# A change to a kernel

A Trainium2 kernel in Tile. Each change is traced through the code before it is run; then its result is given, and at the end why.

## The inputs

From the reference program:

~~~python
D_MODEL = 2048
BATCH = 1
SEQ = 256
DEPTH = 1
HY_WIDTH = D_MODEL // 2
ATT_WIDTH = D_MODEL - HY_WIDTH
HY_ORDER = 2
HY_SHORT = 3
HY_EMB = 33
HY_BANDS = (HY_EMB - 1) // 2
HY_FFN = 64
HY_DIRS = 2
HY_TARGET = 1e-2
HY_FAST_DECAY = 0.3
HY_SLOW_DECAY = 1.5
HEAD_DIM = 128
N_HEADS = ATT_WIDTH // HEAD_DIM
N_KV_HEADS = 2
Q_PER_KV = N_HEADS // N_KV_HEADS
KV_WIDTH = N_KV_HEADS * HEAD_DIM
ROPE_THETA = 10000.0
ROPE_AXIS_DIM = HEAD_DIM // 2
GRID_W = 64
Q_BLOCK = 128
IN_WIDTH = (HY_ORDER + 1) * HY_WIDTH + ATT_WIDTH + 2 * KV_WIDTH
N_EXPERTS = 16
EXPERT_FF = 1536
CAPACITY_FACTOR = 2
NORM_EPS = 1e-6
DN_ALPHA = (2 * DEPTH) ** 0.25
DN_BETA = (8 * DEPTH) ** -0.25
kernel_name = "hymba_hyena_gqa_axial_ec_moe_deepnorm"
~~~

The reference program's inputs, by name, type and shape:

~~~text
x: float32 [1, 256, 2048]
w_in: float32 [2048, 4608]
b_in: float32 [4608]
hy_conv_w: float32 [3, 3072]
hy_conv_b: float32 [3072]
hy_ffn_w1: float32 [33, 64]
hy_ffn_b1: float32 [64]
hy_sin_f1: float32 [64]
hy_ffn_w2: float32 [64, 64]
hy_ffn_b2: float32 [64]
hy_sin_f2: float32 [64]
hy_ffn_w3: float32 [64, 4096]
hy_decay: float32 [2, 2, 1024]
hy_skip: float32 [2, 1024]
q_norm: float32 [128]
k_norm: float32 [128]
g_hy: float32 [1024]
g_attn: float32 [1024]
w_out: float32 [2048, 2048]
ln1_g: float32 [2048]
ln1_b: float32 [2048]
w_router: float32 [2048, 16]
b_router: float32 [16]
w_gate: float32 [16, 2048, 1536]
w_up: float32 [16, 2048, 1536]
w_down: float32 [16, 1536, 2048]
ln2_g: float32 [2048]
ln2_b: float32 [2048]
~~~

## The kernel

This version passes the check below. Parts that the changes do not touch are left out, as marked.

~~~python
import math
from contextlib import ExitStack
import numpy as np
import concourse.bass as bass
import concourse.tile as tile
from concourse import mybir
F32 = mybir.dt.float32
FR = mybir.dt.float32r
AF = mybir.ActivationFunctionType
ALU = mybir.AluOpType
AX = mybir.AxisListType
D = 2048
L = 256
KD = D // 128
HW = 1024
NCT = HW // 128
NH = 8
E = 16
FF = 1536
CAP = 32
EPS = 1e-6
ALPHA = 2.0 ** 0.25
SLOT = 3072
# ... lines 24 to 29 stand in the diff
    tau = i + 0.5
    k = np.stack([i, 255 - i])
    th = 2.0 * math.pi * (k + 0.5) / 512.0
    ang = tau[:, None, None] * th[None]
    cf, sf = np.cos(ang), np.sin(ang)
    l = 2 * i[:, None] + np.arange(2)[None]
    al = l[:, :, None] * th[0][None, None]
    fc, fs = np.cos(al), np.sin(al)
    ic = np.cos(ang).transpose(2, 1, 0) / 256.0
    si = np.sin(ang).transpose(2, 1, 0) / 256.0
    f4 = np.float32
    inv = f4(1.0) / (f4(10000.0) ** (np.arange(0, 64, 2, dtype=f4) / f4(64)))
    tok = np.arange(L)
    rang = np.concatenate([(tok // 64).astype(f4)[:, None] * inv, (tok % 64).astype(f4)[:, None] * inv], 1)
    rc, rs = np.cos(rang), np.sin(rang)
    rc2 = np.concatenate([rc, rc], 1).reshape(2, 128, 128).transpose(1, 0, 2)
# ... lines 46 to 52 stand in the diff
    emb = np.concatenate([t[:, None], np.cos(f * w), -np.sin(f * w)], 1).astype(f4)
    embt = emb[l.T.reshape(-1)].T
    sel = np.zeros((128, 16), f4)
    for g in range(4):
        sel[32 * g + np.arange(16), np.arange(16)] = 1.0
    base = np.concatenate([np.eye(128, dtype=f4), sel, np.tile(np.arange(1, 33, dtype=f4), (128, 1)),
                           np.ones((128, 1), f4)], 1)
    return np.ascontiguousarray(mix), np.ascontiguousarray(embt), np.ascontiguousarray(base)
def layout(i):
# ... lines 62 to 68 left out
    dei = np.concatenate([np.arange(0, 128, 2), np.arange(1, 128, 2)])
    cols = []
    qo, ko, vo = 3 * HW, 3 * HW + 1024, 3 * HW + 1280
    cols += [ko + dei, ko + 128 + dei, vo + np.arange(128), vo + 128 + np.arange(128)]
# ... lines 73 to 79 stand in the diff
    hp = np.zeros((128, NCT, 18), np.float32)
    for j in range(3):
        s = slice(j * HW, (j + 1) * HW)
        hp[:, :, 5 * j] = n["b_in"][s].reshape(NCT, 128).T
# ... lines 84 to 90 left out
    wr = np.zeros((128, KD, 32), np.float32)
    wr[:, :, :E] = n["w_router"].reshape(KD, 128, E).transpose(1, 0, 2)
    o["par"] = c(np.concatenate([ln(n["ln1_g"]), ln(n["ln1_b"]), wr.reshape(128, -1),
                                 np.broadcast_to(n["b_router"], (128, E)), n["g_attn"].reshape(NH, 128).T,
                                 hp.reshape(128, -1)], 1))
    nrm = []
# ... lines 97 to 113 stand in the diff
         "w_gate", "w_up", "w_down", "rows"]
# ... lines 115 to 141 stand in the diff
    par = per.tile([128, 712], F32, name="par")
    ident = base[:, 0:128]
    sel = base[:, 128:144]
    iota = base[:, 144:176]
    ones = base[:, 176:177]
    g1, b1 = par[:, 0:16], par[:, 16:32]
    wr = par[:, 32:544].rearrange("p (k e) -> p k e", e=32)
    br = par[:, 544:560]
    g_att = par[:, 560:568]
    hp = par[:, 568:712].rearrange("p (c n) -> p c n", n=18)
    mh = per.tile([128, 8], F32, name="mh")
    V.memset(mh, -0.5)
# ... lines 154 to 217 stand in the diff
        for cst in PI2:
# ... lines 219 to 239 stand in the diff
    sqh = pb.tile([128, L], F32, name="sqh")
    rr = per.tile([128, 2, 2], F32, name="rr")
    kT = pa.tile([128, 2, L], F32, name="kT")
    vt = pa.tile([128, 2, 2, 128], F32, name="vt")
    rsq = pa.tile([128, 2, NH], F32, name="rsq")
# ... lines 245 to 252 stand in the diff
                k = 2 * kp + kk
                c = slice(kk * 384, (kk + 1) * 384)
                for t in range(2):
# ... lines 256 to 263 stand in the diff
        for t in range(2):
            if i < 2:
                vs = slice(256, 384) if i == 0 else slice(0, 128)
                V.tensor_tensor(vt[:, t, i, :], ps[t][:, vs], bq[:, vs], op=ALU.add)
            qs = slice(0, 256) if i == 0 else slice(128, 384) if i == 1 else slice(0, 384)
# ... lines 269 to 285 left out
        for t in range(2):
# ... lines 287 to 291 left out
            for z in range(2):
                V.tensor_tensor(tb[:, :n, z * 64:(z + 1) * 64], raw[:, t, :n, (1 - z) * 64:(2 - z) * 64],
                                tabs[:, m, 1, t, None, z * 64:(z + 1) * 64].to_broadcast([128, n, 64]),
                                op=ALU.mult)
            V.tensor_tensor(ta[:, :n], ta[:, :n], tb[:, :n], op=ALU.add)
            if m == 1:
# ... lines 298 to 304 stand in the diff
                dst = kT[:, j, :]
            else:
                dst = wk.tile([128, L], F32, name="qT", bufs=3)
                qts[heads[j]] = dst
            S.activation(dst, pt, AF.Copy)
            if m == 0:
                attend(heads[j])
# ... lines 312 to 318 stand in the diff
        V.tensor_reduce(st[:, :, 0], ps, axis=AX.X, op=ALU.max)
        V.tensor_tensor(st[:, :, 1], st[:, :, 0], nrsq[:, :, h], op=ALU.mult)
        p = wk.tile([128, 2, L], F32, name="p", bufs=1)
        for t in range(2):
            S.activation(p[:, t, :], ps[:, t, :], AF.Exp, bias=st[:, t, 1:2], scale=rsq[:, t, h:h + 1],
                         accum_out=st[:, t, 2:3])
# ... lines 325 to 337 stand in the diff
        V.scalar_tensor_tensor(mxl[:, 8 + h, :], po, g_att[:, h:h + 1], mxh[:, 8 + h, :].bitcast(F32),
                               op0=ALU.mult, op1=ALU.subtract)
        if h == 0:
            S.activation(sqa, po, AF.Square)
        else:
            sq = wk.tile([128, L], F32, name="sq", bufs=1)
# ... lines 344 to 370 stand in the diff
            V.tensor_tensor(gt[:, :, z, 0, :], od, ev, op=ALU.add)
            if z == 0:
                V.tensor_tensor(gt[:, :, z, 1, :], ev, od, op=ALU.subtract)
            else:
                V.tensor_tensor(gt[:, :, z, 1, :], od, ev, op=ALU.subtract)
        return gt
    def conv(u, gt, o, dcol):
# ... lines 378 to 389 stand in the diff
        t1 = wk.tile([128, 2, 2, 128], F32, name="t1", bufs=1)
        t2 = wk.tile([128, 2, 2, 128], F32, name="t2", bufs=1)
        V.tensor_tensor(t1, pu, gt[:, o], op=ALU.mult)
# ... lines 393 to 399 stand in the diff
        y = wk.tile([128, L], F32, name="y", bufs=1)
        V.scalar_tensor_tensor(y[:, 128:256], u[:, 128:256], dcol, pab[:, 0, :], op0=ALU.mult, op1=ALU.add)
        V.scalar_tensor_tensor(y[:, 0:128], u[:, 0:128], dcol, pab[:, 0, ::-1], op0=ALU.mult, op1=ALU.add)
# ... lines 403 to 413 stand in the diff
            for kk in range(2):
                k = 2 * kp + kk
                for j in range(3):
                    c = slice(kk * 384 + j * 128, kk * 384 + (j + 1) * 128)
                    o = os_[j]
                    T.matmul(o, h[:, c], xh[:, k, :], start=k == 0 and j != 1, stop=False, skip_group_check=True)
                    T.matmul(o, h[:, c], xl[:, k, :], start=False, stop=False, skip_group_check=True)
                    T.matmul(o, l[:, c], xh[:, k, :], start=False, stop=k == KD - 1, skip_group_check=True)
        us = []
        for j in range(3):
            pd = wk.tile([128, L + 2], F32, name="pd", bufs=2)
            G.memset(pd[:, 0:L + 2:L + 1], 0.0)
            cc = lambda m: hp[:, ct, 5 * j + m:5 * j + m + 1]
            S.activation(pd[:, 1:L + 1], os_[j], AF.Identity, bias=cc(0))
            u = wk.tile([128, L], F32, name=f"u{j}", bufs=2)
            S.activation(u, pd[:, 1:L + 1], AF.Identity, bias=cc(4), scale=cc(2))
# ... lines 430 to 435 stand in the diff
        V.tensor_tensor(us[2], us[2], y, op=ALU.mult)
        y = us[2]
        S.activation(mxh[:, ct, :], y, AF.Copy, scale=hp[:, ct, 17:18])
        V.scalar_tensor_tensor(mxl[:, ct, :], y, hp[:, ct, 17:18], mxh[:, ct, :].bitcast(F32),
                               op0=ALU.mult, op1=ALU.subtract)
        if ct == 0:
            G.tensor_tensor(sqh, y, y, op=ALU.mult)
        else:
            sq = wk.tile([128, L], F32, name="sqy", bufs=1)
# ... lines 445 to 484 stand in the diff
                    k = 8 * half + 2 * kp + kk
                    c = slice(kk * cn, (kk + 1) * cn)
                    first, last = kp + kk == 0, kp == 3 and kk == 1
                    for t in range(2):
# ... lines 489 to 575 stand in the diff
    def onehot(e0, n):
        for t in range(2):
# ... lines 578 to 694 stand in the diff
        s.close()
def kernel(**inputs):
    import concourse.bacc as _bacc
# ... lines 698 to 710 left out
~~~

## The check

Each version is built for the chip and then run in the instruction-level simulator with its race detector on. The run must end, and the outputs must be finite and agree with the reference within bounds. A version can fail by a data race, a semaphore race, a deadlock, NaN or inf, wrong values, a read of memory that it has not written, or a refusal by the build. The simulator fills memory that was never written with NaN and refuses most reads of bytes that still belong to an earlier tile. Tile gives a tile its slot at its first write; tiles of one tag take their slots in the order in which the code first writes them, while other ready work may be reordered; a deadlock over slots is found when the kernel is built.

## Change 1, to the kernel above

~~~diff
--- before.py
+++ after.py
@@ -24,6 +24,9 @@
 OUT_CHUNKS = [(0, 384), (384, 384), (768, 384), (1152, 384), (1536, 256), (1792, 256)]
 EG = 4
 MAGIC = 12582912.0
+RA, RB, RC_ = 3, 6, 2
+NSPLIT = 4
+WARM = 4
 PI2 = [6.28125, 0.0019350051879882812, 3.0199159819e-07]
 def constants():
     i = np.arange(128)
@@ -46,7 +49,7 @@
     rs2 = np.concatenate([-rs, rs], 1).reshape(2, 128, 128).transpose(1, 0, 2)
     t = np.linspace(0.0, 1.0, L, dtype=f4)
     nt = -t[l]
-    mix = [cf, sf, fc, fs, ic, si, rc2, rs2, nt]
+    mix = [cf, sf, fc, fs, ic, si, nt, rc2, rs2]
     mix = np.concatenate([m.reshape(128, -1).astype(f4) for m in mix], 1)
     w = f4(2.0 * math.pi) * np.arange(L, dtype=f4)[:, None] / f4(L)
     f = np.linspace(1e-4, 15, 16, dtype=f4)[None]
@@ -73,7 +76,7 @@
     cols += [qo + h * 128 + dei for h in range(NH)]
     qkv = np.concatenate(cols)
     hy = np.concatenate([j * HW + ct * 128 + np.arange(128) for ct in range(NCT) for j in range(3)])
-    perm = np.concatenate([qkv, hy])
+    perm = np.concatenate([hy, qkv])
     w = n["w_in"][:, perm].reshape(2, 8, 128, 12, 384)
     o["win"] = c(w.transpose(3, 0, 2, 1, 4).reshape(12, 2, 128, SLOT))
     o["bqkv"] = c(n["b_in"][qkv].reshape(1, 1536))
@@ -97,17 +100,19 @@
     for g in (n["q_norm"], n["k_norm"]):
         nrm += [g[0::2], g[1::2], g[1::2], g[0::2]]
     o["nrm"] = c(np.concatenate(nrm).reshape(1, 512))
-    o["ffn"] = c(np.concatenate([n["hy_ffn_w2"], n["hy_ffn_b1"][:, None], n["hy_sin_f1"][:, None],
-                                 n["hy_ffn_b2"][:, None], n["hy_sin_f2"][:, None]], 1))
+    ffn = np.concatenate([n["hy_ffn_w2"], n["hy_ffn_b1"][:, None], n["hy_sin_f1"][:, None],
+                          n["hy_ffn_b2"][:, None], n["hy_sin_f2"][:, None]], 1)
+    o["ffn"] = c(np.concatenate([ffn, ffn], 0))
     o["emb"] = c(np.concatenate([embt, n["hy_ffn_w1"]], 1))
-    o["w3"] = c(n["hy_ffn_w3"].reshape(64, 4, NCT, 128).transpose(2, 0, 1, 3).reshape(NCT, 64, 512))
+    w3 = n["hy_ffn_w3"].reshape(64, 4, NCT, 128).transpose(2, 0, 1, 3).reshape(NCT, 64, 512)
+    o["w3"] = c(np.concatenate([w3, w3], 1))
     o["dec"] = c(n["hy_decay"].reshape(4, NCT, 128).transpose(1, 0, 2).reshape(NCT, 1, 512))
     wo = n["w_out"].reshape(2, 8, 128, D)
     o["wo"] = c(np.concatenate([wo[:, :, :, a:a + b].transpose(0, 2, 1, 3).reshape(2, 128, 8 * b)
                                 for a, b in OUT_CHUNKS], 2))
     for k in ("w_gate", "w_up"):
         o[k] = c(n[k].reshape(E, 8, 2, 128, FF).transpose(0, 1, 3, 2, 4).reshape(E, 8, 128, SLOT))
-    o["w_down"] = c(n["w_down"].reshape(E, 4, 3, 128, 2, 1024).transpose(0, 4, 1, 3, 2, 5).reshape(E, 8, 128, SLOT))
+    o["w_down"] = c(n["w_down"].reshape(E, 12, 128, 8, 256).transpose(0, 3, 2, 1, 4).reshape(E, 8, 128, SLOT))
     o["rows"] = c(np.stack([n["ln1_g"], n["ln1_b"], n["ln2_g"], n["ln2_b"]]).reshape(1, 4 * D))
     return o
 ORDER = ["mixc", "base", "xt", "xr", "win", "bqkv", "par", "nrm", "ffn", "emb", "w3", "dec", "wo",
@@ -115,27 +120,27 @@
 def body(tc, a, out, upto=None):
     nc = tc.nc
     V, S, G, T, Q = nc.vector, nc.scalar, nc.gpsimd, nc.tensor, nc.sync
-    PSUM = bass.MemoryType.PSUM
     main = ExitStack()
     def bcast(ap, n, off=0):
         return bass.AP(tensor=ap.tensor, offset=ap.offset + off, ap=[[0, 128], [1, n]])
     per = main.enter_context(tc.tile_pool(name="per", bufs=1, side="left"))
-    ring_a = main.enter_context(tc.tile_pool(name="ra", bufs=3, side="left"))
+    ring_a = main.enter_context(tc.tile_pool(name="ra", bufs=RA, side="left"))
     s1b = ExitStack()
     pb = s1b.enter_context(tc.tile_pool(name="pb", bufs=1, side="left"))
     s1a = ExitStack()
     pa = s1a.enter_context(tc.tile_pool(name="pa", bufs=1, side="right"))
     wk = s1a.enter_context(tc.tile_pool(name="wk", bufs=2, side="right"))
-    sps = ExitStack()
-    ps_ip = sps.enter_context(tc.tile_pool(name="ps_ip", bufs=2, space=PSUM))
-    ps_f = sps.enter_context(tc.tile_pool(name="ps_f", bufs=1, space=PSUM))
-    ps_m = sps.enter_context(tc.tile_pool(name="ps_m", bufs=3, space=PSUM))
+    psum = main.enter_context(tc.tile_pool(name="psum", bufs=2, space=bass.MemoryType.PSUM))
     rings = [ring_a]
     state = {"n": 0}
     def slot():
         p = rings[state["n"] % len(rings)]
         state["n"] += 1
         return p.tile([128, SLOT], F32, name="w", tag="w")
+    def bank(shape, tag="m"):
+        return psum.tile(shape, F32, name=tag, tag=tag, bufs=4 if tag == "m" else 2)
+    def big(dt=F32):
+        return per.tile([128, 4096], dt, name="big", tag="big", bufs=2)
     def dump(t, cols):
         Q.dma_start(out.rearrange("b s d -> (b s) d")[:t.shape[0], :cols], t)
     base = per.tile([128, 177], F32, name="base")
@@ -154,64 +159,65 @@
     def rsqrt(o, v, shape):
         G.tensor_tensor(o, v, mh[:, 0:1].to_broadcast(shape) if len(shape) == 2 else
                         mh[:, None, 0:1].to_broadcast(shape), op=ALU.pow)
-    emb = pa.tile([33, 320], F32, name="emb")
-    Q.dma_start(emb, a["emb"])
-    ffn = pa.tile([64, 68], F32, name="ffn")
-    Q.dma_start(ffn, a["ffn"])
-    xh = pa.tile([128, KD, L], FR, name="xh")
-    xl = pa.tile([128, KD, L], FR, name="xl")
+    warm = wk.tile([128, 512], F32, name="warm", tag="dc", bufs=1)
+    G.memset(warm, 0.0)
+    pw = bank([128, 512])
+    for _ in range(WARM):
+        T.matmul(pw, warm[:, :128], warm, start=True, stop=True)
+    emb = wk.tile([33, 320], F32, name="emb", tag="w3", bufs=2)
+    ffn = pa.tile([128, 68], F32, name="ffn")
+    xh = big(FR).rearrange("p (k t) -> p k t", t=L)
+    xl = big(FR).rearrange("p (k t) -> p k t", t=L)
+    wt = {}
     def load_win(i):
-        ts = []
+        wt[i] = []
         for h in range(2):
             t = slot()
-            if i == 0:
-                for q in range(4):
-                    Q.dma_start(t[:, q * 768:(q + 1) * 768], a["win"][i, h, :, q * 768:(q + 1) * 768])
-            else:
-                Q.dma_start(t, a["win"][i, h])
-            ts.append(t)
-        return ts
+            Q.dma_start(t, a["win"][i, h])
+            wt[i].append(t)
     xs = [slot(), None]
-    wt = {}
-    def xload(h, q):
-        Q.dma_start(xs[h][:, q * 1024:(q + 1) * 1024],
-                    a["xt"][:, 8 * h + 4 * q:8 * h + 4 * q + 4, :].rearrange("p k t -> p (k t)"))
-        s = xs[h][:, q * 1024:(q + 1) * 1024]
-        k = 8 * h + 4 * q
-        dh = xh[:, k:k + 4, :].rearrange("p k t -> p (k t)")
+    def xload(h, q, n):
+        s = xs[h][:, q * 256:(q + n) * 256]
+        k = 8 * h + q
+        Q.dma_start(s, a["xt"][:, k:k + n, :].rearrange("p k t -> p (k t)"))
+        dh = xh[:, k:k + n, :].rearrange("p k t -> p (k t)")
         S.activation(dh, s, AF.Copy)
-        V.tensor_tensor(xl[:, k:k + 4, :].rearrange("p k t -> p (k t)"), s, dh.bitcast(F32), op=ALU.subtract)
-    xload(0, 0)
-    t0 = slot()
-    for q in range(4):
-        Q.dma_start(t0[:, q * 768:(q + 1) * 768], a["win"][0, 0, :, q * 768:(q + 1) * 768])
-        if q == 0:
-            xload(0, 1)
-    xs[1] = slot()
-    xload(1, 0)
-    xload(1, 1)
-    Q.dma_start(base, a["base"])
-    mixc = pa.tile([128, 2050], F32, name="mixc")
-    Q.dma_start(mixc, a["mixc"])
-    Q.dma_start(par, a["par"])
-    tab = lambda n: mixc[:, n * 256:(n + 1) * 256].rearrange("p (a b) -> p a b", a=2)
-    CF, SF, FC, FS, IC, IS, RC, RS = [tab(n) for n in range(8)]
-    NT = mixc[:, 2048:2050]
-    nrm = wk.tile([128, 512], F32, name="nrm", tag="w3", bufs=2)
-    Q.dma_start(nrm, bcast(a["nrm"], 512))
-    t1 = slot()
-    Q.dma_start(t1, a["win"][0, 1])
-    wt[0] = [t0, t1]
+        V.tensor_tensor(xl[:, k:k + n, :].rearrange("p k t -> p (k t)"), s, dh.bitcast(F32), op=ALU.subtract)
     def split(src, n):
-        h = pb.tile([128, 768], FR, name="sh", bufs=4)
-        l = pb.tile([128, 768], FR, name="sl", bufs=4)
+        h = pb.tile([128, 768], FR, name="sh", bufs=NSPLIT)
+        l = pb.tile([128, 768], FR, name="sl", bufs=NSPLIT)
         S.activation(h[:, :n], src, AF.Copy)
         V.tensor_tensor(l[:, :n], src, h[:, :n].bitcast(F32), op=ALU.subtract)
         return h, l
-    h2 = pa.tile([64, L], F32, name="h2")
+    w0 = [slot()]
+    def wpart(h, q, n):
+        Q.dma_start(w0[h][:, q * 768:(q + n) * 768], a["win"][0, h, :, q * 768:(q + n) * 768])
+    xload(0, 0, 2)
+    wpart(0, 0, 1)
+    xload(0, 2, 2)
+    wpart(0, 1, 1)
+    Q.dma_start(emb, a["emb"])
+    Q.dma_start(ffn, a["ffn"])
+    xload(0, 4, 4)
+    wpart(0, 2, 2)
+    xs[1] = slot()
+    xload(1, 0, 4)
+    w0.append(slot())
+    wpart(1, 0, 2)
+    xload(1, 4, 4)
+    wpart(1, 2, 2)
+    wt[0] = w0
+    Q.dma_start(par, a["par"])
+    Q.dma_start(base, a["base"])
+    mixc = pa.tile([128, 1538], F32, name="mixc")
+    Q.dma_start(mixc, a["mixc"][:, 0:1538])
+    tab = lambda n: mixc[:, n * 256:(n + 1) * 256].rearrange("p (a b) -> p a b", a=2)
+    CF, SF, FC, FS, IC, IS = [tab(n) for n in range(6)]
+    NT = mixc[:, 1536:1538]
+    h2 = pa.tile([128, 128], F32, name="h2")
     def sine(dst, ps, b, f):
-        t = wk.tile([64, L], F32, name="sa", tag="hw", bufs=2)
-        r = wk.tile([64, L], F32, name="sb", tag="hw", bufs=2)
+        t = wk.tile([128, 128], F32, name="sa", tag="hw", bufs=2)
+        r = wk.tile([128, 128], F32, name="sb", tag="hw", bufs=2)
         V.tensor_scalar(t, ps, b, f, op0=ALU.add, op1=ALU.mult)
         V.tensor_scalar(r, t, 1.0 / (2.0 * math.pi), MAGIC, op0=ALU.mult, op1=ALU.add)
         V.tensor_scalar(r, r, -MAGIC, None, op0=ALU.add)
@@ -219,21 +225,27 @@
             V.scalar_tensor_tensor(t, r, -cst, t, op0=ALU.mult, op1=ALU.add)
         V.tensor_scalar(t, t, 3.1415925, -3.1415925, op0=ALU.min, op1=ALU.max)
         S.activation(dst, t, AF.Sin)
-    p1 = ps_f.tile([64, L], F32, name="f", tag="f")
-    T.matmul(p1, emb[:, 256:320], emb[:, 0:256], start=True, stop=True)
-    h1 = wk.tile([64, L], F32, name="h1", tag="dc", bufs=1)
-    sine(h1, p1, ffn[:, 64:65], ffn[:, 65:66])
-    p2 = ps_f.tile([64, L], F32, name="f", tag="f")
-    T.matmul(p2, ffn[:, 0:64], h1, start=True, stop=True)
-    sine(h2, p2, ffn[:, 66:67], ffn[:, 67:68])
-    if upto == "h2":
-        dump(h2, 256)
-        return _close(s1a, s1b, sps, main)
+    def filter_mlp():
+        p1 = bank([128, 128])
+        for z in range(2):
+            T.matmul(p1[64 * z:64 * z + 64, :], emb[:, 256:320], emb[:, 128 * z:128 * z + 128], start=True, stop=True)
+        h1 = wk.tile([128, 128], F32, name="h1", tag="dc", bufs=1)
+        sine(h1, p1, ffn[:, 64:65], ffn[:, 65:66])
+        p2 = bank([128, 128])
+        for z in range(2):
+            zs = slice(64 * z, 64 * z + 64)
+            T.matmul(p2[zs, :], ffn[zs, 0:64], h1[zs, :], start=True, stop=True)
+        sine(h2, p2, ffn[:, 66:67], ffn[:, 67:68])
     tabs = pa.tile([128, 2, 2, 2, 128], F32, name="tabs")
-    for m in range(2):
-        for z, tb_ in enumerate((RC, RS)):
-            gsl = nrm[:, (2 * m + z) * 128:(2 * m + z + 1) * 128]
-            G.tensor_tensor(tabs[:, m, z], tb_, gsl[:, None, :].to_broadcast([128, 2, 128]), op=ALU.mult)
+    def rope_tables():
+        rcs = wk.tile([128, 2, 2, 128], F32, name="rcs", tag="t2", bufs=1)
+        Q.dma_start(rcs.rearrange("p z a b -> p (z a b)"), a["mixc"][:, 1538:2050])
+        nrm = wk.tile([128, 512], F32, name="nrm", tag="w3", bufs=2)
+        Q.dma_start(nrm, bcast(a["nrm"], 512))
+        for m in range(2):
+            for z, tb_ in enumerate((rcs[:, 0], rcs[:, 1])):
+                gsl = nrm[:, (2 * m + z) * 128:(2 * m + z + 1) * 128]
+                G.tensor_tensor(tabs[:, m, z], tb_, gsl[:, None, :].to_broadcast([128, 2, 128]), op=ALU.mult)
     mxh = pb.tile([128, KD, L], FR, name="mxh")
     mxl = pb.tile([128, KD, L], FR, name="mxl")
     sqa = pb.tile([128, L], F32, name="sqa")
@@ -245,8 +257,8 @@
     nrsq = pa.tile([128, 2, NH], F32, name="nrsq")
     qts = {}
     def qkv_slot(i):
-        ts = wt.pop(i)
-        ps = [ps_ip.tile([128, 512], F32, name=f"ip{t}", tag=f"ip{t}") for t in range(2)]
+        ts = wt.pop(NCT + i)
+        ps = [bank([128, 512], f"ip{t}") for t in range(2)]
         for kp in range(8):
             h, l = split(ts[kp // 4][:, (kp % 4) * 768:(kp % 4 + 1) * 768], 768)
             for kk in range(2):
@@ -256,8 +268,8 @@
                     ts_ = slice(t * 128, (t + 1) * 128)
                     o = ps[t][:, :384]
                     T.matmul(o, xh[:, k, ts_], h[:, c], start=k == 0, stop=False)
-                    T.matmul(o, xh[:, k, ts_], l[:, c], start=False, stop=False)
-                    T.matmul(o, xl[:, k, ts_], h[:, c], start=False, stop=k == KD - 1)
+                    T.matmul(o, xl[:, k, ts_], h[:, c], start=False, stop=False)
+                    T.matmul(o, xh[:, k, ts_], l[:, c], start=False, stop=k == KD - 1)
         bq = wk.tile([128, 384], F32, name="bq", bufs=1)
         Q.dma_start(bq, bcast(a["bqkv"], 384, i * 384))
         raw = wk.tile([128, 2, 3, 128], F32, name="raw", bufs=1)
@@ -298,7 +310,7 @@
                 for j in range(2):
                     V.tensor_scalar(ta[:, j], ta[:, j], r[:, t, j:j + 1], None, op0=ALU.mult)
         for j in range(n):
-            pt = ps_m.tile([128, L], F32, name="m", tag="m")
+            pt = bank([128, L])
             for t in range(2):
                 T.transpose(pt[:, t * 128:(t + 1) * 128], rot[t][:, j, :], ident)
             if m == 1:
@@ -312,7 +324,7 @@
     def attend(h):
         kv = h // 4
         qT = qts.pop(h)
-        ps = ps_m.tile([128, 2, L], F32, name="m", tag="m")
+        ps = bank([128, 2, L])
         for t in range(2):
             T.matmul(ps[:, t, :], qT[:, t * 128:(t + 1) * 128], kT[:, kv, :], start=True, stop=True)
         st = wk.tile([128, 2, 4], F32, name="st", bufs=2)
@@ -325,13 +337,13 @@
         V.reciprocal(st[:, :, 3], st[:, :, 2])
         for t in range(2):
             V.tensor_scalar(p[:, t, :], p[:, t, :], st[:, t, 3:4], None, op0=ALU.mult)
-        pt = ps_m.tile([128, 2, L], F32, name="m", tag="m")
+        pt = bank([128, 2, L])
         for kb in range(2):
             for t in range(2):
                 T.transpose(pt[:, kb, t * 128:(t + 1) * 128], p[:, t, kb * 128:(kb + 1) * 128], ident)
         pT = wk.tile([128, 2, L], F32, name="pT", bufs=1)
         S.activation(pT, pt, AF.Copy)
-        po = ps_m.tile([128, L], F32, name="m", tag="m")
+        po = bank([128, L])
         for kb in range(2):
             T.matmul(po, vt[:, kb, kv, :], pT[:, kb, :], start=kb == 0, stop=kb == 1)
         S.activation(mxh[:, 8 + h, :], po, AF.Copy, scale=g_att[:, h:h + 1])
@@ -344,27 +356,29 @@
             S.activation(sq, po, AF.Square)
             G.tensor_tensor(sqa, sqa, sq, op=ALU.add)
     def filters(ct):
-        w3 = wk.tile([64, 512], F32, name="w3", bufs=2)
+        w3 = wk.tile([128, 512], F32, name="w3", bufs=2)
         Q.dma_start(w3, a["w3"][ct])
         dc = wk.tile([128, 512], F32, name="dc", bufs=1)
         Q.dma_start(dc, bcast(a["dec"], 512, ct * 512))
         S.activation(dc, dc, AF.Abs)
         pm = wk.tile([128, 2, 2, L], F32, name="pm", bufs=1)
-        for par_ in range(2):
-            ph = ps_f.tile([128, 512], F32, name="f", tag="f")
-            T.matmul(ph, h2[:, par_ * 128:(par_ + 1) * 128], w3, start=True, stop=True)
+        ph = [bank([128, 512]) for _ in range(2)]
+        for z in range(2):
+            zs = slice(64 * z, 64 * z + 64)
+            T.matmul(ph[z], h2[zs, :], w3[zs, :], start=True, stop=True)
+        for z in range(2):
             hw = wk.tile([128, 512], F32, name="hw", bufs=2)
-            S.activation(hw, dc, AF.Exp, scale=NT[:, par_:par_ + 1])
-            V.tensor_tensor(hw, hw, ph, op=ALU.mult)
-            if par_ == 0:
+            S.activation(hw, dc, AF.Exp, scale=NT[:, z:z + 1])
+            V.tensor_tensor(hw, hw, ph[z], op=ALU.mult)
+            if z == 0:
                 G.memset(hw[0:1, 256:512], 0.0)
-            G.tensor_tensor(pm[:, 0, par_], hw[:, 0:256], hw[:, 256:512], op=ALU.add)
-            G.tensor_tensor(pm[:, 1, par_], hw[:, 0:256], hw[:, 256:512], op=ALU.subtract)
+            G.tensor_tensor(pm[:, 0, z], hw[:, 0:256], hw[:, 256:512], op=ALU.add)
+            G.tensor_tensor(pm[:, 1, z], hw[:, 0:256], hw[:, 256:512], op=ALU.subtract)
         gt = wk.tile([128, 2, 2, 2, 128], F32, name="gt", bufs=2)
         for z, tb_ in enumerate((FC, FS)):
-            pe = ps_f.tile([128, 2, L], F32, name="f", tag="f")
-            for par_ in range(2):
-                T.matmul(pe[:, par_, :], tb_[:, par_, :], pm[:, z, par_, :], start=True, stop=True)
+            pe = bank([128, 2, L])
+            for p_ in range(2):
+                T.matmul(pe[:, p_, :], tb_[:, p_, :], pm[:, z, p_, :], start=True, stop=True)
             ev = wk.tile([128, 2, 128], F32, name="ev", bufs=1)
             S.activation(ev.rearrange("p a b -> p (a b)"), pe[:, 0, :], AF.Copy)
             od = pe[:, 1, :].rearrange("p (a b) -> p a b", a=2)
@@ -378,12 +392,12 @@
         cs = wk.tile([128, 2, 128], F32, name="cs", bufs=2)
         V.tensor_tensor(cs[:, 0, :], u[:, 128:256], u[:, 127::-1], op=ALU.add)
         V.tensor_tensor(cs[:, 1, :], u[:, 128:256], u[:, 127::-1], op=ALU.subtract)
-        pt = ps_m.tile([128, 2, 128], F32, name="m", tag="m")
+        pt = bank([128, 2, 128])
         for z in range(2):
             T.transpose(pt[:, z, :], cs[:, z, :], ident)
         ct = wk.tile([128, 2, 128], F32, name="cst", bufs=2)
         S.activation(ct, pt, AF.Copy)
-        pu = ps_m.tile([128, 2, 2, 128], F32, name="m", tag="m")
+        pu = bank([128, 2, 2, 128])
         for z, tb_ in enumerate((CF, SF)):
             for kt in range(2):
                 T.matmul(pu[:, z, kt, :], tb_[:, kt, :], ct[:, z, :], start=True, stop=True)
@@ -393,7 +407,7 @@
         V.tensor_tensor(t2, pu, gt[:, o, ::-1], op=ALU.mult)
         V.tensor_tensor(t1[:, 0], t1[:, 0], t1[:, 1], op=ALU.subtract)
         G.tensor_tensor(t2[:, 0], t2[:, 0], t2[:, 1], op=ALU.add)
-        pab = ps_m.tile([128, 2, 128], F32, name="m", tag="m")
+        pab = bank([128, 2, 128])
         for z, (rq, tb_) in enumerate(((t1, IC), (t2, IS))):
             for kt in range(2):
                 T.matmul(pab[:, z, :], rq[:, 0, kt, :], tb_[:, kt, :], start=kt == 0, stop=kt == 1)
@@ -403,11 +417,10 @@
         V.tensor_tensor(y[:, 128:256], y[:, 128:256], pab[:, 1, :], op=ALU.add)
         V.tensor_tensor(y[:, 0:128], y[:, 0:128], pab[:, 1, ::-1], op=ALU.subtract)
         return y
-    def hy_slot(ct):
-        gt = filters(ct)
-        ts = wt.pop(4 + ct)
-        pA = ps_ip.tile([128, 2, L], F32, name="ip0", tag="ip0")
-        pB = ps_ip.tile([128, 512], F32, name="ip1", tag="ip1")
+    def hy_proj(ct):
+        ts = wt.pop(ct)
+        pA = bank([128, 2, L], "ip0")
+        pB = bank([128, 512], "ip1")
         os_ = [pA[:, 0, :], pA[:, 1, :], pB[:, :L]]
         for kp in range(8):
             h, l = split(ts[kp // 4][:, (kp % 4) * 768:(kp % 4 + 1) * 768], 768)
@@ -430,6 +443,8 @@
             V.scalar_tensor_tensor(u, pd[:, 0:L], cc(1), u, op0=ALU.mult, op1=ALU.add)
             V.scalar_tensor_tensor(u, pd[:, 2:L + 2], cc(3), u, op0=ALU.mult, op1=ALU.add)
             us.append(u)
+        return us
+    def hy_mix(ct, us, gt):
         z = conv(us[0], gt, 0, hp[:, ct, 15:16])
         V.tensor_tensor(us[1], us[1], z, op=ALU.mult)
         y = conv(us[1], gt, 1, hp[:, ct, 16:17])
@@ -445,40 +460,55 @@
             G.tensor_tensor(sq, y, y, op=ALU.mult)
             G.tensor_tensor(sqh, sqh, sq, op=ALU.add)
     def token_rms(sq, z):
-        pr = ps_m.tile([128, 2], F32, name="m", tag="m")
+        pr = bank([128, 2])
         for t in range(2):
             T.matmul(pr[:, t:t + 1], sq[:, t * 128:(t + 1) * 128], ones, start=True, stop=True)
         V.tensor_scalar(rr[:, z], pr, 1.0 / HW, EPS, op0=ALU.mult, op1=ALU.add)
         rsqrt(rr[:, z], rr[:, z], [128, 2])
+    for ct in range(NCT):
+        if ct:
+            load_win(ct)
+        us = hy_proj(ct)
+        if ct == 0:
+            filter_mlp()
+        gt = filters(ct)
+        hy_mix(ct, us, gt)
+    token_rms(sqh, 0)
     for i in range(4):
-        if i:
-            wt[i] = load_win(i)
+        load_win(NCT + i)
+        if i == 0:
+            rope_tables()
         qkv_slot(i)
     token_rms(sqa, 1)
-    for ct in range(NCT):
-        wt[4 + ct] = load_win(4 + ct)
-        hy_slot(ct)
-    token_rms(sqh, 0)
     if upto == "mix":
-        dump(mxh.rearrange("p a b -> p (a b)")[:, 0:2048].bitcast(F32), 2048)
-        Q.dma_start(out.rearrange("b s d -> (b s) d")[128:256, :], mxh.rearrange("p a b -> p (a b)")[:, 2048:4096].bitcast(F32))
-        return _close(s1a, s1b, sps, main)
+        s1a.close()
+        for z in range(2):
+            Q.dma_start(out.rearrange("b s d -> (b s) d")[128 * z:128 * z + 128, :],
+                        mxh.rearrange("p a b -> p (a b)")[:, z * 2048:(z + 1) * 2048].bitcast(F32))
+        return _close(s1b, main)
     s1a.close()
-    sps.close()
-    sps = ExitStack()
-    ps_o = sps.enter_context(tc.tile_pool(name="ps_o", bufs=2, space=PSUM))
-    ps_t = sps.enter_context(tc.tile_pool(name="ps_t", bufs=2, space=PSUM))
-    pr_ = main.enter_context(tc.tile_pool(name="pr", bufs=1, side="right"))
-    ring_b = main.enter_context(tc.tile_pool(name="rb", bufs=6, side="right"))
-    res = pr_.tile([128, 2, D], F32, name="res")
+    ring_b = main.enter_context(tc.tile_pool(name="rb", bufs=RB, side="right"))
+    res = big().rearrange("p (t d) -> p t d", t=2)
     Q.dma_start(res, a["xr"])
     for t in range(2):
         S.activation(res[:, t, :], res[:, t, :], AF.Copy, scale=ALPHA)
-    for half in (1, 0):
-        for c0, cn in OUT_CHUNKS:
+    gw = pb.tile([128, KD, 32], F32, name="gw")
+    V.tensor_tensor(gw, wr, g1[:, :, None].to_broadcast([128, KD, 32]), op=ALU.mult)
+    pc = bank([128, 2, E])
+    for k in range(KD):
+        T.matmul(pc[:, 0, :], ones.to_broadcast([128, 128]), gw[:, k, :E], start=k == 0, stop=k == KD - 1)
+    for k in range(KD):
+        T.matmul(pc[:, 1, :], b1[:, k:k + 1].to_broadcast([128, 128]), wr[:, k, :E], start=k == 0, stop=k == KD - 1)
+    rb = per.tile([128, 2, E], F32, name="rb")
+    V.tensor_copy(rb[:, 0, :], pc[:, 0, :])
+    V.tensor_tensor(rb[:, 1, :], pc[:, 1, :], br, op=ALU.add)
+    bs = per.tile([128, 2, 8, 6], F32, name="bs")
+    pl = None
+    for half in (0, 1):
+        for ci, (c0, cn) in enumerate(OUT_CHUNKS):
             t_ = slot()
             Q.dma_start(t_[:, :8 * cn], a["wo"][half, :, 8 * c0:8 * (c0 + cn)])
-            ps = [ps_o.tile([128, 512], F32, name=f"o{t}", tag=f"o{t}") for t in range(2)]
+            ps = [bank([128, 512], f"ip{t}") for t in range(2)]
             for kp in range(4):
                 h, l = split(t_[:, kp * 2 * cn:(kp + 1) * 2 * cn], 2 * cn)
                 for kk in range(2):
@@ -489,87 +519,86 @@
                         ts_ = slice(t * 128, (t + 1) * 128)
                         o = ps[t][:, :cn]
                         T.matmul(o, mxh[:, k, ts_], h[:, c], start=first, stop=False)
-                        T.matmul(o, mxh[:, k, ts_], l[:, c], start=False, stop=False)
-                        T.matmul(o, mxl[:, k, ts_], h[:, c], start=False, stop=last)
+                        T.matmul(o, mxl[:, k, ts_], h[:, c], start=False, stop=False)
+                        T.matmul(o, mxh[:, k, ts_], l[:, c], start=False, stop=last)
             for t in range(2):
                 rs_ = res[:, t, c0:c0 + cn]
                 V.scalar_tensor_tensor(rs_, ps[t][:, :cn], rr[:, half, t:t + 1], rs_, op0=ALU.mult, op1=ALU.add)
+            if half == 1:
+                if ci == 0:
+                    pl = bank([128, L])
+                for k in range(c0 // 128, (c0 + cn) // 128):
+                    pt = bank([128, L])
+                    for t in range(2):
+                        T.transpose(pt[:, t * 128:(t + 1) * 128], res[:, t, k * 128:(k + 1) * 128], ident)
+                    rt = pb.tile([128, L], F32, name="rt", bufs=2)
+                    S.activation(rt, pt, AF.Copy)
+                    T.matmul(pl[32 * (k % 4):32 * (k % 4) + 32, :], gw[:, k, :], rt, start=k < 4, stop=k >= KD - 4)
+                for q in range((c0 + 255) // 256 if ci else 0, (c0 + cn) // 256):
+                    for t in range(2):
+                        V.bn_stats(bs[:, t, q, :], res[:, t, q * 256:(q + 1) * 256])
+    lt = pb.tile([128, L], F32, name="lt", tag="rt", bufs=2)
+    S.activation(lt, pl, AF.Copy)
     s1b.close()
-    rings.append(ring_b)
-    rings.append(ring_b)
     pm_ = main.enter_context(tc.tile_pool(name="pm", bufs=1, side="left"))
-    mw = main.enter_context(tc.tile_pool(name="mw", bufs=2, side="left"))
-    def layer_norm(t):
-        bs = mw.tile([128, 4, 6], F32, name="bs", bufs=2)
-        for q in range(4):
-            V.bn_stats(bs[:, q, :], res_of[0][:, t, q * 512:(q + 1) * 512])
-        mv = mw.tile([128, 4], F32, name="mv", bufs=2)
-        V.bn_aggr(mv[:, 0:2], bs)
+    ring_c = main.enter_context(tc.tile_pool(name="rc", bufs=RC_, side="left"))
+    rings[:] = [ring_b] * RB + [ring_c] * RC_ + [ring_a] * RA
+    state["n"] = 0
+    def moments(t):
+        mv = pm_.tile([128, 5], F32, name="mv", bufs=2)
+        V.bn_aggr(mv[:, 0:2], bs[:, t])
         V.tensor_scalar(mv[:, 2:3], mv[:, 1:2], EPS, None, op0=ALU.add)
         G.tensor_tensor(mv[:, 3:4], mv[:, 2:3], mh[:, 0:1], op=ALU.pow)
+        V.tensor_scalar(mv[:, 4:5], mv[:, 0:1], -1.0, None, op0=ALU.mult)
         return mv
-    res_of = [res]
-    xn = res
-    x1T = pm_.tile([128, KD, L], F32, name="x1T", tag="big")
-    for t in range(2):
-        mv = layer_norm(t)
-        V.tensor_scalar(xn[:, t, :], res[:, t, :], mv[:, 0:1], mv[:, 3:4], op0=ALU.subtract, op1=ALU.mult)
-    if upto == "xn":
-        Q.dma_start(out.rearrange("b (t p) d -> p (b t) d", p=128), xn)
-        return _close(sps, main)
-    for k in range(KD):
-        pt = ps_t.tile([128, L], F32, name="t", tag="t")
-        for t in range(2):
-            T.transpose(pt[:, t * 128:(t + 1) * 128], xn[:, t, k * 128:(k + 1) * 128], ident)
-        if k % 2:
-            S.activation(x1T[:, k, :], pt, AF.Identity, bias=b1[:, k:k + 1], scale=g1[:, k:k + 1])
-        else:
-            V.tensor_scalar(x1T[:, k, :], pt, g1[:, k:k + 1], b1[:, k:k + 1], op0=ALU.mult, op1=ALU.add)
-    pl = ps_o.tile([128, L], F32, name="o0", tag="o0")
-    for k in range(KD):
-        j = k % 4
-        T.matmul(pl[32 * j:32 * j + 32, :], wr[:, k, :], x1T[:, k, :], start=k < 4, stop=k >= KD - 4)
-    lt = mw.tile([128, L], F32, name="lt", bufs=1)
-    S.activation(lt, pl, AF.Copy)
-    pg = ps_o.tile([128, 2, E], F32, name="o1", tag="o1")
+    pg = bank([128, 2, E])
     for t in range(2):
         T.matmul(pg[:, t, :], lt[:, t * 128:(t + 1) * 128], sel, start=True, stop=True)
+    xn = res
     aff = pm_.tile([128, 2, E], F32, name="aff")
-    V.tensor_tensor(aff, pg, br[:, None, :].to_broadcast([128, 2, E]), op=ALU.add)
-    sm = mw.tile([128, 2, 3], F32, name="sm", bufs=1)
+    mvs = [moments(t) for t in range(2)]
+    for t in range(2):
+        mv = mvs[t]
+        V.scalar_tensor_tensor(aff[:, t], rb[:, 0], mv[:, 4:5], pg[:, t], op0=ALU.mult, op1=ALU.add)
+        V.scalar_tensor_tensor(aff[:, t], aff[:, t], mv[:, 3:4], rb[:, 1], op0=ALU.mult, op1=ALU.add)
+    sm = pm_.tile([128, 2, 3], F32, name="sm")
     V.tensor_reduce(sm[:, :, 0], aff, axis=AX.X, op=ALU.max)
     V.tensor_tensor(aff, aff, sm[:, :, 0:1].to_broadcast([128, 2, E]), op=ALU.subtract)
     S.activation(aff, aff, AF.Exp)
     V.tensor_reduce(sm[:, :, 1], aff, axis=AX.X, op=ALU.add)
     V.reciprocal(sm[:, :, 2], sm[:, :, 1])
     V.tensor_tensor(aff, aff, sm[:, :, 2:3].to_broadcast([128, 2, E]), op=ALU.mult)
-    pf = ps_o.tile([E, L], F32, name="o0", tag="o0")
+    for t in range(2):
+        mv = mvs[t]
+        nb = pm_.tile([128, 1], F32, name="nb", bufs=2)
+        G.tensor_tensor(nb, mv[:, 4:5], mv[:, 3:4], op=ALU.mult)
+        S.activation(xn[:, t, :], res[:, t, :], AF.Identity, bias=nb, scale=mv[:, 3:4])
+    pf = bank([E, L])
     for t in range(2):
         T.transpose(pf[:, t * 128:(t + 1) * 128], aff[:, t, :], ident)
-    at = mw.tile([E, L], F32, name="at", bufs=1)
-    wk_ = mw.tile([E, L], F32, name="wk_", bufs=1)
-    gtm = mw.tile([E, L], F32, name="gtm", bufs=1)
-    eqm = mw.tile([E, L], F32, name="eqm", bufs=1)
-    m8 = mw.tile([E, 32], F32, name="m8", bufs=1)
-    nq = mw.tile([E, 1], F32, name="nq", bufs=1)
-    V.tensor_copy(at, pf)
-    S.activation(wk_, at, AF.Copy)
+    at = pm_.tile([E, L], F32, name="at")
+    gtm = pm_.tile([E, L], F32, name="gtm")
+    eqm = pm_.tile([E, L], F32, name="eqm")
+    cg = pm_.tile([E, L], F32, name="cg")
+    ce = pm_.tile([E, L], F32, name="ce")
+    m8 = pm_.tile([E, 32], F32, name="m8")
+    nq = pm_.tile([E, 1], F32, name="nq")
+    src = pf
     for i in range(4):
-        V.max(m8[:, 8 * i:8 * i + 8], wk_)
+        V.max(m8[:, 8 * i:8 * i + 8], src)
         if i < 3:
-            V.match_replace(wk_, m8[:, 8 * i:8 * i + 8], wk_, -1.0)
-    V.tensor_scalar(gtm, at, m8[:, 31:32], None, op0=ALU.is_gt)
-    V.tensor_reduce(nq, gtm, axis=AX.X, op=ALU.add)
-    V.tensor_scalar(nq, nq, -1.0, float(CAP), op0=ALU.mult, op1=ALU.add)
-    V.tensor_scalar(eqm, at, m8[:, 31:32], None, op0=ALU.is_equal)
-    V.tensor_tensor_scan(wk_, eqm, eqm, 0.0, op0=ALU.add, op1=ALU.bypass)
-    V.scalar_tensor_tensor(eqm, wk_, nq, eqm, op0=ALU.is_le, op1=ALU.mult)
-    V.tensor_tensor(gtm, gtm, eqm, op=ALU.add)
-    V.tensor_tensor_scan(wk_, gtm, gtm, 0.0, op0=ALU.add, op1=ALU.bypass)
-    V.tensor_tensor(wk_, wk_, gtm, op=ALU.mult)
-    psl = ps_o.tile([128, 2, E], F32, name="o1", tag="o1")
+            V.match_replace(at, m8[:, 8 * i:8 * i + 8], src, -1.0)
+            src = at
+    V.tensor_scalar(gtm, pf, m8[:, 31:32], None, op0=ALU.is_gt, op1=ALU.add, accum_out=nq)
+    V.tensor_scalar(eqm, pf, m8[:, 31:32], None, op0=ALU.is_equal)
+    V.tensor_tensor_scan(cg, gtm, gtm, 0.0, op0=ALU.add, op1=ALU.bypass)
+    V.tensor_tensor_scan(ce, eqm, eqm, nq[:, 0:1], op0=ALU.add, op1=ALU.bypass)
+    G.tensor_tensor(cg, cg, gtm, op=ALU.mult)
+    V.tensor_tensor(ce, ce, eqm, op=ALU.mult)
+    V.tensor_tensor(cg, cg, ce, op=ALU.add)
+    psl = bank([128, 2, E])
     for t in range(2):
-        T.transpose(psl[:, t, :], wk_[:, t * 128:(t + 1) * 128], ident[:E, :E])
+        T.transpose(psl[:, t, :], cg[:, t * 128:(t + 1) * 128], ident[:E, :E])
     slt = pm_.tile([128, 2, E], F32, name="slt")
     V.tensor_copy(slt, psl)
     oh = pm_.tile([128, 2, E, CAP], F32, name="oh")
@@ -578,117 +607,126 @@
             V.tensor_tensor(oh[:, t, e0:e0 + n, :], iota[:, None, :].to_broadcast([128, n, CAP]),
                             slt[:, t, e0:e0 + n, None].to_broadcast([128, n, CAP]), op=ALU.is_equal)
     onehot(0, EG)
-    sps.close()
-    ps_gu = main.enter_context(tc.tile_pool(name="ps_gu", bufs=1, space=PSUM))
-    ps_tr = main.enter_context(tc.tile_pool(name="ps_tr", bufs=1, space=PSUM))
-    ps_y = main.enter_context(tc.tile_pool(name="ps_y", bufs=1, space=PSUM))
-    ps_s = main.enter_context(tc.tile_pool(name="ps_s", bufs=1, space=PSUM))
-    def gather(g):
-        xg = pm_.tile([128, KD, EG * CAP], F32, name="xg", bufs=1)
-        for k in range(KD):
-            pt = ps_s.tile([128, EG * CAP], F32, name=f"s{k % 4}", tag=f"s{k % 4}")
-            for t in range(2):
-                T.matmul(pt, xn[:, t, k * 128:(k + 1) * 128],
-                         oh[:, t, EG * g:EG * (g + 1), :].rearrange("p e c -> p (e c)"), start=t == 0, stop=t == 1)
-            if k % 2:
-                S.activation(xg[:, k, :], pt, AF.Identity, bias=b1[:, k:k + 1], scale=g1[:, k:k + 1])
-            else:
-                V.tensor_scalar(xg[:, k, :], pt, g1[:, k:k + 1], b1[:, k:k + 1], op0=ALU.mult, op1=ALU.add)
-        return xg
-    acc = pm_.tile([128, 2, D], F32, name="acc", tag="big")
+    xgs = {}
+    def gather(g, k):
+        if k == 0:
+            xgs[g] = pm_.tile([128, KD, EG * CAP], F32, name="xg", tag="xg", bufs=2)
+        xg = xgs[g]
+        pt = bank([128, EG * CAP])
+        for t in range(2):
+            T.matmul(pt, xn[:, t, k * 128:(k + 1) * 128],
+                     oh[:, t, EG * g:EG * (g + 1), :].rearrange("p e c -> p (e c)"), start=t == 0, stop=t == 1)
+        if k % 2:
+            S.activation(xg[:, k, :], pt, AF.Identity, bias=b1[:, k:k + 1], scale=g1[:, k:k + 1])
+        else:
+            V.tensor_scalar(xg[:, k, :], pt, g1[:, k:k + 1], b1[:, k:k + 1], op0=ALU.mult, op1=ALU.add)
+    acc = big().rearrange("p (t d) -> p t d", t=2)
+    def row_tiles(r0, fill):
+        rows = pm_.tile([64, D], F32, name="rows", tag="xg", bufs=2)
+        lead = pm_.tile([64, 128], F32, name="lead", bufs=1)
+        G.memset(lead, fill)
+        for z in range(2):
+            G.dma_start(rows[32 * z:32 * z + 1, :], a["rows"][:, (r0 + z) * D:(r0 + z + 1) * D])
+        def chunk(z, q, tag="m"):
+            p = bank([128, 512], tag)
+            zs = slice(32 * z, 32 * z + 1)
+            T.matmul(p, lead[zs, :], rows[zs, q * 512:(q + 1) * 512], start=True, stop=True)
+            return p
+        return chunk
     def init_acc():
-        al = mw.tile([1, 128], F32, name="al", bufs=1)
-        V.memset(al, ALPHA)
+        chunk = row_tiles(0, ALPHA)
         for q in range(4):
             cs = slice(q * 512, (q + 1) * 512)
-            pc = []
-            for z in range(2):
-                row = mw.tile([1, 512], F32, name="row", bufs=1)
-                Q.dma_start(row, a["rows"][:, z * D + q * 512:z * D + (q + 1) * 512])
-                p = ps_s.tile([128, 512], F32, name=f"s{z}", tag=f"s{z}")
-                T.matmul(p, al, row, start=True, stop=True)
-                pc.append(p)
+            p = chunk(0, q)
             for t in range(2):
-                V.tensor_tensor(acc[:, t, cs], xn[:, t, cs], pc[0], op=ALU.mult)
+                V.tensor_tensor(acc[:, t, cs], xn[:, t, cs], p, op=ALU.mult)
+            p = chunk(1, q)
             for t in range(2):
-                V.tensor_tensor(acc[:, t, cs], acc[:, t, cs], pc[1], op=ALU.add)
-    def expert(e, xg):
+                V.tensor_tensor(acc[:, t, cs], acc[:, t, cs], p, op=ALU.add)
+    def proj(e, nm, tag, pre=None):
+        xg = xgs[e // EG]
         c0 = (e % EG) * CAP
-        g4 = mw.tile([128, 2, 4, CAP], F32, name="g4", bufs=1)
-        pt = ps_tr.tile([128, L], F32, name="tr", tag="tr")
+        p = bank([128, 512], tag)
+        for s in range(8):
+            w = slot()
+            Q.dma_start(w, a[nm][e, s])
+            if pre:
+                pre(s)
+            for kk in range(2):
+                k = 2 * s + kk
+                for j in range(4):
+                    T.matmul(p[32 * j:32 * j + 32, :384], xg[:, k, c0:c0 + CAP],
+                             w[:, kk * FF + j * 384:kk * FF + (j + 1) * 384], start=k == 0, stop=k == KD - 1)
+        return p[:, :384]
+    def expert(e):
+        pre = None
+        if e == 0:
+            for k in range(4):
+                gather(0, k)
+            def pre(s):
+                for k in (2 * s + 4, 2 * s + 5):
+                    if k < KD:
+                        gather(0, k)
+        pg_ = proj(e, "w_gate", "ip0", pre)
+        h = pm_.tile([128, 384], F32, name="h", bufs=2)
+        S.activation(h, pg_, AF.Silu)
+        pu_ = proj(e, "w_up", "ip1")
+        V.tensor_tensor(h, h, pu_, op=ALU.mult)
+        g4 = pm_.tile([128, 2, 4, CAP], F32, name="g4", bufs=1)
+        pt = bank([128, L])
         for t in range(2):
             V.tensor_scalar(g4[:, t], oh[:, t, e, None, :].to_broadcast([128, 4, CAP]), aff[:, t, e:e + 1], None,
                             op0=ALU.mult)
             T.transpose(pt[:, t * 128:(t + 1) * 128], g4[:, t].rearrange("p q c -> p (q c)"), ident)
-        sc = mw.tile([128, L], F32, name="sc", bufs=2)
+        sc = pm_.tile([128, L], F32, name="sc", bufs=2)
         S.activation(sc, pt, AF.Copy)
-        pgu = []
-        for nm in ("w_gate", "w_up"):
-            p = ps_gu.tile([128, 384], F32, name=nm, tag=nm)
-            for s in range(8):
-                w = slot()
-                Q.dma_start(w, a[nm][e, s])
-                for kk in range(2):
-                    k = 2 * s + kk
-                    for j in range(4):
-                        T.matmul(p[32 * j:32 * j + 32, :], xg[:, k, c0:c0 + CAP],
-                                 w[:, kk * FF + j * 384:kk * FF + (j + 1) * 384], start=k == 0, stop=k == KD - 1)
-            pgu.append(p)
-        h = mw.tile([128, 384], F32, name="h", bufs=2)
-        S.activation(h, pgu[0], AF.Silu)
-        V.tensor_tensor(h, h, pgu[1], op=ALU.mult)
-        pt = ps_tr.tile([128, 3, 128], F32, name="tr", tag="tr")
+        if e == 0:
+            init_acc()
+            onehot(EG, E - EG)
+        pt = bank([128, 3, 128])
         for c in range(3):
             T.transpose(pt[:, c, :], h[:, c * 128:(c + 1) * 128], ident)
-        hT = mw.tile([128, 3, 128], F32, name="hT", bufs=2)
+        hT = pm_.tile([128, 3, 128], F32, name="hT", bufs=2)
         S.activation(hT, pt, AF.Copy)
-        for hf in range(2):
-            py = ps_y.tile([128, L], F32, name="y", tag="y")
-            for j in range(4):
-                w = slot()
-                Q.dma_start(w, a["w_down"][e, hf * 4 + j])
-                for c in range(3):
-                    for q in range(4):
-                        T.matmul(py[32 * q:32 * q + 32, :], hT[:, c, 32 * j:32 * j + 32],
-                                 w[:, c * 1024 + q * 256:c * 1024 + (q + 1) * 256],
-                                 start=j + c == 0, stop=j == 3 and c == 2)
-            ys = mw.tile([128, L], F32, name="ys", bufs=2)
+        for n in range(8):
+            py = bank([128, L])
+            w = slot()
+            Q.dma_start(w, a["w_down"][e, n])
+            for c in range(3):
+                for j in range(4):
+                    T.matmul(py[32 * j:32 * j + 32, :], hT[:, c, 32 * j:32 * j + 32],
+                             w[:, (3 * j + c) * 256:(3 * j + c + 1) * 256], start=c == 0, stop=c == 2)
+            ys = pm_.tile([128, L], F32, name="ys", bufs=2)
             S.activation(ys, py, AF.Copy)
+            po = bank([128, 2, L])
+            ds_ = slice(n * 256, (n + 1) * 256)
             for t in range(2):
-                pss = [ps_s.tile([128, L], F32, name=f"s{q}", tag=f"s{q}") for q in range(4)]
-                for q in range(4):
-                    qs = slice(32 * q, 32 * q + 32)
-                    T.matmul(pss[q], sc[qs, t * 128:(t + 1) * 128], ys[qs, :], start=True, stop=True)
-                for q in range(4):
-                    d0 = hf * 1024 + q * 256
-                    V.tensor_tensor(acc[:, t, d0:d0 + 256], acc[:, t, d0:d0 + 256], pss[q], op=ALU.add)
+                T.matmul(po[:, t, :], sc[:, t * 128:(t + 1) * 128], ys, start=True, stop=True)
+            V.tensor_tensor(acc[:, :, ds_], acc[:, :, ds_], po, op=ALU.add)
+            if e % EG == EG - 1 and e + 1 < E:
+                for k in (2 * n, 2 * n + 1):
+                    gather(e // EG + 1, k)
+            if e == n_exp - 1:
+                for t in range(2):
+                    V.bn_stats(bs[:, t, n, :], acc[:, t, ds_])
     n_exp = E if upto is None else int(upto)
-    xg = None
     for e in range(n_exp):
-        if e % EG == 0:
-            xg = gather(e // EG)
-        expert_first = e == 0
-        if expert_first:
-            init_acc()
-            onehot(EG, E - EG)
-        expert(e, xg)
-    on = mw.tile([1, 128], F32, name="al", bufs=1)
-    V.memset(on, 1.0)
+        expert(e)
+        if e == max(n_exp - 2, 0):
+            rowf = row_tiles(2, 1.0)
     gb = [slot(), slot()]
     for z in range(2):
         for q in range(4):
-            row = mw.tile([1, 512], F32, name="row", bufs=1)
-            Q.dma_start(row, a["rows"][:, (2 + z) * D + q * 512:(2 + z) * D + (q + 1) * 512])
-            p = ps_tr.tile([128, 512], F32, name="tr", tag="tr")
-            T.matmul(p, on, row, start=True, stop=True)
-            S.activation(gb[z][:, q * 512:(q + 1) * 512], p, AF.Copy)
-    res_of[0] = acc
+            S.activation(gb[z][:, q * 512:(q + 1) * 512], rowf(z, q, f"ip{q % 2}"), AF.Copy)
     for t in range(2):
-        mv = layer_norm(t)
-        V.tensor_scalar(acc[:, t, :], acc[:, t, :], mv[:, 0:1], mv[:, 3:4], op0=ALU.subtract, op1=ALU.mult)
-        V.tensor_tensor(acc[:, t, :], acc[:, t, :], gb[0][:, :D], op=ALU.mult)
-        V.tensor_tensor(acc[:, t, :], acc[:, t, :], gb[1][:, :D], op=ALU.add)
-        Q.dma_start(out.rearrange("b (t p) d -> p (b t) d", p=128)[:, t, :], acc[:, t, :])
+        mv = moments(t)
+        for q in range(2):
+            cs = slice(q * 1024, (q + 1) * 1024)
+            V.scalar_tensor_tensor(acc[:, t, cs], acc[:, t, cs], mv[:, 0:1], gb[0][:, cs],
+                                   op0=ALU.subtract, op1=ALU.mult)
+            V.scalar_tensor_tensor(acc[:, t, cs], acc[:, t, cs], mv[:, 3:4], gb[1][:, cs],
+                                   op0=ALU.mult, op1=ALU.add)
+            Q.dma_start(out.rearrange("b (t p) d -> p (b t) d", p=128)[:, t, cs], acc[:, t, cs])
     main.close()
 def _close(*st):
     for s in st:
~~~

### Trace

1. Hunks in order.
- Constants RA=3, RB=6, RC_=2, NSPLIT=4, WARM=4. `mix` puts `nt` before the rope tables, and `perm` becomes hy, then qkv.
- `ffn` and `w3` are doubled to 128 rows; `w_down` is reshaped.
- One PSUM pool holds `m` (4 bufs), `ip0` (2) and `ip1` (2). Tag `big` (2 bufs) holds xh, xl, res and acc.
- Warm matmuls, a reordered prologue, and the filter MLP on two halves of 64 partitions.
- Hyena slots now run before qkv.
- Router sums `pc`/`rb`, statistics `bs`, and `pl` built during half 1; `lt` is in `pb`.
- `moments`, top-k without a copy, `gather` per k, `row_tiles`, one `po` matmul pair per chunk, and a new final norm.

2. Host layouts. `cf, sf, fc, fs, ic, si` fill 6*256 = 1536 columns and `nt` 1536:1538. The rope tables fill 1538:2050, as `a["mixc"][:, 1538:2050]` reads. hy slots are 0..7 and qkv slots 8..11; `wt.pop(ct)` and `wt.pop(NCT + i)` agree with `load_win`. These close.

3. w_down. Row block 3j+c of 128 rows, column block n of 256. `h` at partition 32j+cap, column c*128+p, is FF index 128*(3j+c)+p, which meets `w[:, (3 * j + c) * 256:...]`. Quadrant j of `py` is a partial sum, and the K=128 product with `sc` adds the four quadrants. The starts at c=0 fall in different quadrants, so each clears only its own bits, as the Trainium skill's PSUM page states. Closed.

4. PSUM. 4+2+2 banks are exactly 8. Does `pl` starve its tag? It holds one of four `m` banks through half 1; each `pt` is released by its copy to `rt`. No cycle is seen.

5. Filter MLP. z=0 writes p2[0:64] from rows 0..63, z=1 writes p2[64:128] from rows 64..127: different row tiles in one bank but different quadrants. The PSUM page quotes a vendor warning per bank, while its measured collision is per bank and quadrant. This stays a small risk. `ph` uses two banks, since both outputs there cover all partitions.

6. Tag `big`. The first writes come as xh, xl, res, acc. res needs xh or xl released, after qkv_slot(3); acc needs the other released, long past. No cycle.

7. SBUF in the middle stage. `per` is about 36928 bytes, `ra` 36864, `pb` 24576+32768+2048+2048+2048 = 63488, and `rb` 73728: 211008 against about 212,800. It fits. In stage one the change is +33280 for `per` (big 32768, rb 128, bs 384), +4096 for `pb`, and −36608 for `pa` (xh/xl 32768, mixc 2048, emb 1280, h2 512): +768 bytes. Some wk tiles are in lines left out, so that total cannot be formed.

8. Last stage. `per`+`ra` is 73792, `rc` 24576, `rb` 73728, and pm_ roughly 37900 (xg 16384, oh 4096, five [E,L] tiles 5120, h 3072, hT 3072, sc and ys 4096, the rest small): near 209996, about 3 KiB under. It fits.

9. `lt` lives in `pb`, `s1b.close()` follows its write, and then `T.matmul(pg[:, t, :], lt[...], sel, ...)` reads it. If releases depend on all accessors of the tile, later pm_ tiles wait for this read. If the close fixes the accessors, it is a late read. The printed lines do not settle which, so it remains a possibility only.

10. Router algebra. `rb[:,0]` is the column sum of g1*wr, and `rb[:,1]` is b1·wr+br. `aff = (pg − mean*rb0)*rstd + rb1` is correct. The wr columns 16:32 are zero from the host. Closed, provided the mean and variance are right.

11. Who writes `bs`? The only writes before the first `moments` are `V.bn_stats(bs[:, t, q, :], res[:, t, q * 256:(q + 1) * 256])` under `for q in range((c0 + 255) // 256 if ci else 0, (c0 + cn) // 256)`. By hand over OUT_CHUNKS:
- ci=0, c0=0, cn=384: range(0, 1), q=0.
- ci=1, c0=384, cn=384: 639//256 = 2, 768//256 = 3, q=2.
- ci=2, c0=768, cn=384: 1023//256 = 3, 1152//256 = 4, q=3.
- ci=3, c0=1152, cn=384: 1407//256 = 5, 1536//256 = 6, q=5.
- ci=4, c0=1536, cn=256: 1791//256 = 6 up to 7, q=6.
- ci=5, c0=1792, cn=256: 2047//256 = 7 up to 8, q=7.

The set is {0,2,3,5,6,7}. q=1 (columns 256..511) and q=4 (1024..1279) straddle chunk edges. The start rounds up, so the chunk that completes them skips them.

12. Does any line fill those entries? `bs = per.tile([128, 2, 8, 6], ...)` has no memset, and the other `bn_stats(bs[:, t, n, :], acc...)` runs in the last expert. `V.bn_aggr(mv[:, 0:2], bs[:, t])` reads all eight groups, two of them unwritten. `bs` has its own slot in `per`, which nothing used earlier, so its bytes are the never-written fill, NaN. Mean and rstd, then aff and xn, would follow.

13. Remaining places. Top-k: `ce` starts its scan at `nq`, so ties take ranks nq+1 upward and ranks above 32 match no iota. Slots are unique. Tag `xg`: xgs[0], rows, xgs[1] in the slot of rows, xgs[2] in that of xgs[0], xgs[3], and then rows after expert 14 in the slot of xgs[2], last read in expert 11. No cycle. `gather(0, k)` keeps ahead: at s, k up to 2s+5 is issued and 2s+1 is needed. The final norm uses all eight n, so `bs` is complete there.

14. Weighing. The missing groups 1 and 4 of `bs` are certain on every schedule. The late read of `lt`, the shared p2 bank and the stage-one space are only possible. The forecast is that the run stops or is flagged at the first `bn_aggr`, as a read of memory never written; if that read were let through, the same fault would appear as NaN.

Verdict before the run: it reads memory that it has not written, or goes out of bounds (chance of passing: 3 in 100).

### Result

The version read memory that it had not written, or went out of bounds.

~~~text
RuntimeError: Attempt to read data for sbuf tensor bs_3583 (id: 544) accessed memory that's partially uninitialized
~~~

## Trying a fix

Steps 11 and 12 found it: `bs_3583` in the message is the tile `bs`, partially uninitialized because groups q=1 and q=4 are skipped. Each group must be written by the chunk that completes it, so the start must round down to `c0 // 256`.

~~~diff
--- before.py
+++ after.py
@@ -535,5 +535,5 @@
                     S.activation(rt, pt, AF.Copy)
                     T.matmul(pl[32 * (k % 4):32 * (k % 4) + 32, :], gw[:, k, :], rt, start=k < 4, stop=k >= KD - 4)
-                for q in range((c0 + 255) // 256 if ci else 0, (c0 + cn) // 256):
+                for q in range(c0 // 256, (c0 + cn) // 256):
                     for t in range(2):
                         V.bn_stats(bs[:, t, q, :], res[:, t, q * 256:(q + 1) * 256])
~~~

The ranges become {0}, {1, 2}, {3}, {4, 5}, {6}, {7}: each of the eight groups is written once, after both chunks that make up its columns. No tile or space is added. What stays open lies behind the stop: the read of `lt` after `s1b.close()`, the rewritten top-k, and the last norm. The build already accepted the slots and space, so a pass is likely. Chance of passing: 86 in 100.

The patched version passed the check.

The pass confirms that all eight groups of `bs` are written before they are read; the patched version was not run on a chip. It cures the fault and gives up nothing of the change. Two wordings are too strong: "both chunks that make up its columns" holds only for groups 1 and 4, as the others lie within one chunk; and "must round down" is one choice, since a loop after the chunks would also serve. The list of what lies behind the stop is loose: in the code the read of `lt` stands before `bn_aggr`, and the expert stage after it was open too.

## Why change 1 failed

The deciding rule is the checker's: most reads, `bn_aggr`'s here among them, must find bytes that were written as part of the tile they read. `bs` has no memset, so every group that `bn_aggr` folds in needs a `bn_stats` before it.

The earlier kernel was protected by `for q in range(4)` in `layer_norm`, which covered a whole row of `res` in one place.

By the code, a chip would fold leftover bytes into the mean and variance and corrupt router and norm (not run).

The trace in hindsight. The forecast and its cause are right. Step 11 decided it by running the loop over all six chunks, and step 12 followed the unwritten groups to `bn_aggr`. The pass of the patched version settles for build and simulator the doubts on `lt` read after `s1b.close()`, on space, and on the shared `p2` bank, all of which it keeps; on a chip the `p2` case was not run. Step 7 left the total of stage one open because of left-out lines. The slots that step 13 gives to tag `xg` are a guess about the allocator, and nothing hangs on it.

To carry over. When statistics over fixed groups are moved into a loop over chunks of other widths, list the group indices that every chunk emits and check that their union is what the aggregate reads, with each group emitted no earlier than the chunk that completes it.
